# A change to a kernel

A Trainium2 kernel in raw Bass. Each change is traced through the code before it is run; then its result is given, and at the end why.

## The inputs

From the reference program:

~~~python
D_MODEL = 1024
BATCH = 1
SEQ = 1024
DEPTH = 1
GRID_W = 64
CTX_LEN = 256
D_MIX = D_MODEL
GLA_WIDTH = D_MIX // 2
GLA_HEADS = 4
GLA_DV = GLA_WIDTH // GLA_HEADS
GLA_DK = GLA_DV // 2
GLA_QK = GLA_HEADS * GLA_DK
GLA_LOWRANK = 16
GLA_TAU = 16.0
GLA_CHUNK = 64
SC_WIDTH = D_MIX - GLA_WIDTH
D_FF = 2816
EPS = 1e-6
COL_K = 0
COL_V = COL_K + GLA_QK
COL_AF = COL_V + GLA_WIDTH
COL_AB = COL_AF + GLA_LOWRANK
COL_Q = COL_AB + GLA_LOWRANK
COL_OG = COL_Q + GLA_QK
COL_SB = COL_OG + GLA_WIDTH
COL_SC = COL_SB + SC_WIDTH
COL_SX = COL_SC + SC_WIDTH
D_IN = COL_SX + SC_WIDTH
RWKV_HEAD = 64
RWKV_HEADS = 8
RWKV_DIM = RWKV_HEADS * RWKV_HEAD
W_LORA = 64
A_LORA = 64
G_LORA = 128
DECAY_SCALE = math.exp(-0.5)
LNX_EPS = 64e-5
ATT_HEADS = 8
ATT_KV_HEADS = 2
ATT_HEAD = 64
ATT_DIM = ATT_HEADS * ATT_HEAD
KV_DIM = ATT_KV_HEADS * ATT_HEAD
WINDOW = 128
BLOCK = 128
NEG_INF = -1e30
N_EXPERTS = 16
CAPACITY_FACTOR = 2
EXPERT_FF = 1024
NORM_EPS = 1e-6
_drawn_inputs = setup_inputs
def setup_inputs(seed=0):
    out = dict(first_inputs(seed))
    for name, value in second_inputs(seed + 1).items():
        if name != "x":
            out[name + "_2"] = value
    return out
def setup_inputs(seed=0):
    import zlib
    import numpy as np
    out = dict(_drawn_inputs(seed))
    spreads = {}
    factors = {'ctx': 2.711,
     'b_af': 3.37,
     'b_ab': 4.019,
     'g_head': 3.253,
     'b_sc': 8.0,
     'b_cf': 8.0,
     'w_up_f_2': 5.1,
     'w_up_b_2': 5.134,
     'k_k_2': 7.899,
     'k_a_2': 3.494,
     'ln_x_b_2': 8.0,
     'attn_sink_2': 8.0}
    for name, (base, spread) in spreads.items():
        noise = np.random.default_rng([zlib.crc32(name.encode()), seed]).standard_normal(out[name].shape)
        drawn = base * np.exp(spread * noise) if base else spread * noise
        out[name] = jnp.asarray(drawn.astype(out[name].dtype))
    for name, factor in factors.items():
        out[name] = (out[name] * factor).astype(out[name].dtype)
    return out
~~~

## The kernel

This version passes the check below. Parts that the changes do not touch are left out, as marked.

~~~python
from contextlib import ExitStack
import numpy as np
import concourse.bass as bass
import concourse.mybir as mybir
F32 = mybir.dt.float32
F32R = mybir.dt.float32r
U32 = mybir.dt.uint32
ALU = mybir.AluOpType
ACT = mybir.ActivationFunctionType
AX = mybir.AxisListType.X
P = 128
KB = 1024
# ... lines 13 to 15 left out
TT, CTT = T // P, CT // P
# ... lines 17 to 19 left out
LOWR = 16
# ... lines 21 to 26 left out
GRID_W = 64
GRID_H = T // GRID_W
C_K, C_V, C_AF, C_Q = 0, 256, 768, 800
C_OG, C_SB, C_SC, C_SX = 1056, 1568, 2080, 2592
RD, RH, RN = 512, 8, 64
# ... lines 32 to 36 left out
AH, AKV, ADH, WIN = 8, 2, 64, 128
NE, CAP, EF = 16, 128, 1024
NEG = -1e30
LEVELS = 7
M_ID, M_UI, M_US, M_LI, M_LS, M_BO, M_LO = 0, 1, 2, 3, 4, 5, 6
M_UP = M_LO + LEVELS
# ... lines 43 to 46 left out
    low = [(r >> (l + 1) == c >> (l + 1)) & ((r >> l) % 2 == 1) & ((c >> l) % 2 == 0) for l in range(LEVELS)]
# ... lines 48 to 64 left out
        at = 0
# ... lines 66 to 73 left out
    def __init__(self, nc, dram):
        self.nc, self.dram, self.stages = nc, dram, 0
        self.psum = nc.alloc_psum_tensor("psum", [P, 8, 512], F32)
        self.masks = self.at("masks", 0, [P, N_MASKS, P])
        self.pcol = self.at("param_columns", 10.5, [P, 3 * P])
        self.x = self.at("x_stream", 44, [P, TT, D])
    def at(self, name, kb, shape, dtype=F32):
        return self.nc.alloc_sbuf_tensor_at(name, shape, dtype, offset=Core.FIRST + int(kb * KB))
# ... lines 82 to 88 left out
    def mask(self, m):
        return self.masks[:, m, :]
# ... lines 91 to 94 left out
    def __init__(self, core, name):
        self.core, self.nc, self.name = core, core.nc, name
# ... lines 97 to 103 left out
        before = 100 + ((n + 2) % Core.BANKS) * Core.BANK
        if n > 0:
            @opened.gpsimd
            def _(pool):
                pool.sem_clear(range(before, before + Core.BANK))
        self.b = opened
        return self
    def sem(self, name):
        assert len(self.handles) < Core.BANK
        h = self.nc.alloc_semaphore(f"{self.name}_{name}", self.first + len(self.handles))
        self.handles.append(h)
        return h
    def sems(self, *names):
        return [self.sem(n) for n in names]
# ... lines 118 to 129 left out
def high_part(nc, out, src, scale=1.0):
    return nc.scalar.activation(out, src, ACT.Copy, scale=scale)
# ... lines 132 to 139 left out
    nc, dram, ps = core.nc, core.dram, core.psum
# ... lines 141 to 149 left out
    core.ctx = core.at("ctx_tiles", 170, [P, CTT, D])
    core.x0 = core.at("x_tiles", 116, [P, TT, D])
# ... lines 152 to 161 left out
        def _(pool):
            nc.gpsimd.memset(rows[:], 0.0).then_inc(zeroed, 1)
            nc.gpsimd.memset(ones[:], 1.0).then_inc(zeroed, 1)
# ... lines 165 to 262 left out
def stage_norm_turn(core, name, jobs, scratch_kb, store=None, load=()):
    nc, ps = core.nc, core.psum
# ... lines 265 to 272 left out
        rows_in, squares, root_in, rooted, inverse, scaled, normed, turned = s.sems(
            "rows_in", "squares", "root_in", "rooted", "inverse", "scaled", "normed", "turned")
# ... lines 275 to 340 left out
        def _(pool):
            for t, (_, _, shift, _, _) in enumerate(tiles):
                if shift is not None:
                    pool.wait_ge(scaled, t + 1)
                    nc.gpsimd.tensor_tensor(hbuf[:, t % 2], hbuf[:, t % 2], shift, ALU.add).then_inc(normed, 1)
# ... lines 346 to 368 left out
def stage_project_mix(core):
    nc, dram, ps = core.nc, core.dram, core.psum
    w_in = dram["w_in"][0]
    NT = CTT + TT
# ... lines 373 to 378 left out
    low = core.low = core.at("gate_low", 186, [2 * LOWR, NT * P])
# ... lines 380 to 385 left out
        part = core.hT_ctx if t0 < CT else core.hT_x
# ... lines 387 to 539 left out
def stage_gates(core):
    nc, dram, ps = core.nc, core.dram, core.psum
    NT = CTT + TT
# ... lines 543 to 546 left out
    pl = core.pl = core.at("chunk_decay", 10, [P, 4, NT])
# ... lines 548 to 559 left out
        def _(pool):
            nc.gpsimd.memset(wg[:], 0.0).then_inc(zeroed, 1)
            nc.gpsimd.memset(reset[:], 1.0).then_inc(zeroed, 1)
            pool.wait_ge(zeroed, 2)
            nc.gpsimd.memset(reset.ap().rearrange("p (c t) -> p c t", t=CH)[:, :, 0:1], 0.0).then_inc(zeroed, 1)
        @s.b.sync
        def _(sp):
            sp.wait_ge(zeroed, 1)
            sp.dma_start(wg[0:LOWR, 0, :], dram["w_af"][0]).then_inc(w_in, 16)
            sp.dma_start(wg[LOWR:2 * LOWR, 1, :], dram["w_ab"][0]).then_inc(w_in, 16)
# ... lines 570 to 640 left out
    nc, ps = core.nc, core.psum
# ... lines 642 to 644 left out
    kh = core.at("k_hat", 36, [P, 4, P])
    khT = core.at("k_hat_tm", 38, [P, 4, P])
    att = core.at("scores", 40, [P, 2, 4, P])
    vs = core.at("v_chunk", 112, [P, 2, GV])
# ... lines 649 to 652 left out
        zeroed, kh_done, v_staged, qk_staged, turned, khT_done, att_mm, att_done, o_mm, s_mm, s_done, o_out = s.sems(
            "zeroed", "kh_done", "v_staged", "qk_staged", "turned", "khT_done", "att_mm", "att_done", "o_mm", "s_mm",
            "s_done", "o_out")
# ... lines 656 to 678 left out
            def take_turned():
                nc.scalar.activation(khT[:], ps[:, 2, :].rearrange("p (u t) -> p u t", u=4), ACT.Copy
                                     ).then_inc(khT_done, 1)
# ... lines 682 to 748 left out
            def turn():
                for u in U:
                    ins = nc.tensor.transpose(ps[:, 2, u * P:(u + 1) * P], kh[:, u], core.mask(M_ID))
                ins.then_inc(turned, 1)
# ... lines 753 to 802 left out
    nc, ps = core.nc, core.psum
# ... lines 804 to 810 left out
        gain_in, summed, squared, order, rooted, gated, scaled, done, turned, out_done = s.sems(
            "gain_in", "summed", "squared", "order", "rooted", "gated", "scaled", "done", "turned", "out_done")
        @s.b.sync
        def _(sp):
            sp.dma_start(gain[:], dram_row(core.dram["g_head"], DV)).then_inc(gain_in, 16)
        @s.b.gpsimd
        def _(pool):
            pool.wait_ge(gain_in, 16)
            for t in range(TT):
                o = og[:, t].rearrange("p (h n) -> p h n", n=DV)
                nc.gpsimd.tensor_tensor(o, o, gain.ap().unsqueeze(1).to_broadcast([P, NH, DV]), ALU.mult
                                        ).then_inc(gated, 1)
# ... lines 823 to 870 left out
    nc, ps = core.nc, core.psum
# ... lines 872 to 882 left out
        x_in, high, low, used, y_mm, squared, order, rooted, taken, added, stored = s.sems(
            "x_in", "high", "low", "used", "y_mm", "squared", "order", "rooted", "taken", "added", "stored")
# ... lines 885 to 955 left out
            def _(pool):
                pool.wait_ge(x_in, 16)
                for t in range(TT):
                    pool.wait_ge(taken, t + 1)
                    nc.gpsimd.tensor_tensor(x[:, t], x[:, t], y[:], ALU.add).then_inc(added, 1)
# ... lines 961 to 985 left out
def stage_ffn_up(core, hT):
    nc, dram, ps = core.nc, core.dram, core.psum
# ... lines 988 to 996 left out
    with Stage(core, "ffn_up") as s:
        w_in = [s.sem(f"w_in{m}") for m in range(2)]
        high = [s.sem(f"high{m}") for m in range(2)]
        low = [s.sem(f"low{m}") for m in range(2)]
        zeroed, u_mm, g_mm, u_out, order, conv_done, silu_done, ff_done = s.sems(
# ... lines 1002 to 1014 left out
        def _(pe):
            def products(i, before):
# ... lines 1017 to 1029 left out
        def _(pool):
            for j in range(2):
                nc.gpsimd.memset(pad[j][:], 0.0).then_inc(zeroed, 1)
# ... lines 1033 to 1060 left out
        def _(dve):
# ... lines 1062 to 1064 left out
            def conv(i, before, j):
                n, p = i * 2 + (j - 1), 1 - j
                dve.wait_ge(u_out, i * 2 + j)
                for tap in range(9):
                    r, c = divmod(tap, 3)
                    src = pad[p][:, r:r + GRID_H, c:c + GRID_W]
# ... lines 1071 to 1097 left out
    dram = core.dram
    stage_modulation(core)
    rows = core.rows
    core.hT_x = (core.at("mix_x_high", 84, [P, KD, T], F32R), core.at("mix_x_low", 44, [P, KD, T], F32R))
    core.hT_ctx = (core.at("mix_ctx_high", 76, [P, KD, CT], F32R), core.at("mix_ctx_low", 12, [P, KD, CT], F32R))
# ... lines 1103 to 1111 left out
    core.hT2 = (core.at("ffn_high", 132, [P, KD, T], F32R), core.at("ffn_low", 164, [P, KD, T], F32R))
    stage_norm_turn(core, "norm2", [(core.x, TT, rows[:, R_G2], rows[:, R_SH2], core.hT2, 0)], 80)
    stage_ffn_up(core, core.hT2)
    core.x2 = core.at("x_after_ffn", 132, [P, TT, D])
    stage_into_stream(core, "ffn_down", FB, lambda k, g: core.ff[:, k, g * 512:g * 512 + 512],
                      dram["w_down"][0], 164, 180, 12, 196, core.x2, dram["stream"], rows[:, R_GP2], dram["stream"])
def stage_attention_project(core, hT):
    nc, dram, ps = core.nc, core.dram, core.psum
# ... lines 1120 to 1126 left out
    with Stage(core, "att_in") as s:
# ... lines 1128 to 1161 left out
        def _(pool):
            nc.gpsimd.memset(kd[:, :, 0:P], 0.0)
            nc.gpsimd.memset(kd[:, :, P + T:], 0.0)
            nc.gpsimd.memset(v[:, 0], 0.0)
            nc.gpsimd.memset(v[:, TT + 1], 0.0).then_inc(padded, 1)
        @s.b.scalar
        def _(act):
            for n in range(NB):
                act.wait_ge(mm, n + 1)
                dst, scale = (q[:, n], ADH ** -0.5) if n < 4 else (kd[:, n - 4, P:P + T], 1.0)
                nc.scalar.activation(dst, flat[:, 1024 * (n % 4):1024 * (n % 4) + T], ACT.Copy, scale=scale
                                     ).then_inc(out, 1)
        @s.b.vector
        def _(dve):
            for t in range(TT):
                dve.wait_ge(v_mm, t + 1)
                nc.vector.tensor_copy(v[:, t + 1], ps[:, t, 0:P]).then_inc(v_out, 1)
def stage_attention(core):
    nc, dram, ps = core.nc, core.dram, core.psum
# ... lines 1181 to 1190 left out
    with Stage(core, "att") as s:
# ... lines 1192 to 1201 left out
        def _(sp):
            sp.dma_start(bias[:], dram["alibi"]).then_inc(bias_in, 16)
            sp.dma_start(sink[:], dram["attn_sink_2"].to_broadcast([P, AH])).then_inc(sink_in, 16)
# ... lines 1205 to 1278 left out
        def _(dve):
            dve.wait_ge(bias_in, 16)
            dve.wait_ge(sink_in, 16)
            def work(i, before, edge):
# ... lines 1283 to 1307 left out
                for g in range(2):
# ... lines 1309 to 1320 left out
                    nc.vector.tensor_tensor(y[:, 0, 256 * g:256 * g + 256].rearrange("p (h n) -> p h n", h=H),
                                            ps[:, 6, 0:256].rearrange("p (h n) -> p h n", h=H),
                                            stat[:, g, DEN].unsqueeze(2).to_broadcast([P, H, ADH]), ALU.mult
                                            ).then_inc(y_done, 1)
            blocks(dve, work)
def shifted(dst, src, core, block, act, dve, got, half, done, n):
    nc = core.nc
    def on_scalar():
        nc.scalar.activation(dst, src, ACT.Copy, scale=core.keep[:, bass.ds(block, 1)]).then_inc(got, 1)
    def on_vector():
        dve.wait_ge(got, n + 1)
        nc.vector.scalar_tensor_tensor(out=dst[:, 1:T], in0=src[:, 0:T - 1],
                                       scalar=core.pcol[:, bass.ds(block + PCOL["mu_prev_2"], 1)],
                                       in1=dst[:, 1:T], op0=ALU.mult, op1=ALU.add).then_inc(half, 1)
        dve.wait_ge(half, n + 1)
        nc.vector.scalar_tensor_tensor(out=dst[:, 0:T - 1], in0=src[:, 1:T],
# ... lines 1337 to 1342 stand in the diff
    low = core.lows = core.at("rwkv_low", 124, [P, 3, T])
    core.keep = core.at("shift_keep", 10, [P, 16])
    core.one_ka = core.at("one_minus_ka", 10.0625, [P, 4])
    core.yrT = core.at("rwkv_out_cm", 108, [P, 4, T])
    m4 = core.mask4 = core.at("mask_products", 136, [P, 2, 4, P])
    reset = core.reset = core.at("scan_reset", 140, [P, 2, T])
    w = [core.at(f"w_low{n}", 44 + 4 * n, [P, KD, P]) for n in range(3)]
    with Stage(core, "low") as s:
# ... lines 1351 to 1356 stand in the diff
        @s.b.sync
# ... lines 1358 to 1363 stand in the diff
                pe.wait_ge(w_in[n], 16)
                for h in range(2):
                    for k in range(KD):
                        ins = nc.tensor.matmul(ps[:, 2 * n + h, :], w[n][:, k], hT[:, k, 512 * h:512 * h + 512],
                                               start=(k == 0), stop=(k == KD - 1))
                ins.then_inc(mm, 1)
        @s.b.scalar
        def _(act):
            act.wait_ge(keep_done, 1)
            for n in range(3):
                act.wait_ge(mm, n + 1)
                parts[n][0]()
            for n in range(2):
                act.wait_ge(shift, n + 1)
                nc.scalar.activation(low[:, n], low[:, n], funcs[n]).then_inc(act_done, 1)
        @s.b.vector
        def _(dve):
            c = PCOL["mu_prev_2"]
            nc.vector.tensor_tensor(core.keep[:, 0:RB], core.pcol[:, c:c + RB], core.pcol[:, c + RB:c + 2 * RB],
                                    ALU.add).then_inc(keep_half, 1)
# ... lines 1384 to 1395 left out
        def _(pool):
            nc.gpsimd.memset(reset[:], 1.0).then_inc(ones_done, 1)
            pool.wait_ge(ones_done, 1)
            r = reset.ap().rearrange("p d (c t) -> p d c t", t=CH)
            nc.gpsimd.memset(r[:, 0, :, 0:1], 0.0).then_inc(ones_done, 1)
            nc.gpsimd.memset(r[:, 1, :, CH - 1:CH], 0.0).then_inc(ones_done, 1)
def stage_rwkv_prepare(core, hT, pr):
    nc, dram, ps = core.nc, core.dram, core.psum
    flat = ps.ap().rearrange("p b n -> p (b n)")
    bank2 = lambda n: flat[:, 1024 * n:1024 * n + T]
    src = core.src = core.at("chunk_operands", 148, [P, 2, 4, T])
    vc = core.vc = core.at("v_cm", 180, [P, T])
    bonus = core.bonus = core.at("bonus", 184, [P, T])
    pl = core.pl2 = core.at("pair_chunk_decay", 199, [P, 2, TT])
# ... lines 1410 to 1419 left out
    with Stage(core, "prep") as s:
        w_in = [s.sem(f"w_in{n}") for n in range(3)]
        up_in, rkv_mm, w_mm, a_mm, got, half, shift, sg_done, a_done = s.sems(
# ... lines 1423 to 1431 left out
        def _(sp):
            for n in range(3):
                sp.dma_start(w[n][:], weight_columns(dram["w_in_2"][0], pr * P + n * RD, P)).then_inc(w_in[n], 16)
            for m, lower in enumerate(("w_up", "a_up")):
                for d, side in enumerate("fb"):
                    sp.dma_start(up[64 * d:64 * d + 64, m], dram[f"{lower}_{side}_2"][0][:, bass.ds(pr * P, P)]
                                 ).then_inc(up_in, 16)
# ... lines 1439 to 1494 left out
        def _(pool):
            for d in range(2):
                pool.wait_ge(scan_done, d + 1)
                nc.gpsimd.tensor_tensor(src[:, d, 0], b[d][:], sg[d][:], ALU.subtract).then_inc(diff_done, 1)
                pool.wait_ge(kk_done, 1)
                pool.wait_ge(a_done, d + 1)
                nc.gpsimd.tensor_tensor(src[:, d, 3], a[d][:], kk[:], ALU.mult).then_inc(akk_done, 1)
        @s.b.vector
        def _(dve):
# ... lines 1504 to 1517 left out
            for d in range(2):
# ... lines 1519 to 1522 left out
                nc.vector.tensor_tensor(src[:, d, 2], src[:, d, 2], k[:], ALU.mult).then_inc(kd_done, 1)
            dve.wait_ge(kd_done, 2)
            nc.vector.tensor_tensor(t1[:], src[:, 0, 2], src[:, 1, 2], ALU.add).then_inc(sum_kd, 1)
# ... lines 1526 to 1528 left out
            for d in range(2):
                dve.wait_ge(bar_exp, d + 1)
                dve.wait_ge(kk_done, 1)
                nc.vector.tensor_tensor(src[:, d, 0], kk[:], e[:], ALU.mult).then_inc(bar_used, 1)
                dve.wait_ge(p_exp, d + 1)
                end = CH - 1 if d == 0 else 0
                nc.vector.tensor_copy(pl[:, d], src[:, d, 1].rearrange("p (c t) -> p c t", t=CH)[:, :, end]
                                      ).then_inc(pl_done, 1)
                dve.wait_ge(pl_done, d + 1)
                nc.vector.tensor_tensor(src[:, d, 1], src[:, d, 1], r[:], ALU.mult).then_inc(p_used, 1)
                dve.wait_ge(m_exp, d + 1)
                dve.wait_ge(akk_done, d + 1)
                nc.vector.tensor_tensor(src[:, d, 2:4], src[:, d, 2:4], e.ap().unsqueeze(1).to_broadcast([P, 2, T]),
                                        ALU.mult).then_inc(m_used, 1)
# ... lines 1543 to 1607 stand in the diff
                ins = nc.tensor.transpose(ps[:, t // 4, (t % 4) * P:(t % 4 + 1) * P], core.vc[:, t * P:(t + 1) * P],
                                          core.mask(M_ID))
            ins.then_inc(vt_mm, 1)
# ... lines 1611 to 1829 stand in the diff
    G = 2 * TT
    sq = core.at("pair_squares", 44, [P, TT, P])
# ... lines 1832 to 1834 left out
    col = lambda name: core.pcol[:, bass.ds(pr + PCOL[name], 1)]
    by_head = lambda a: a.ap().rearrange("p t (h n) -> p (t h) n", n=RN)
    with Stage(core, "pair_out") as s:
# ... lines 1838 to 1846 stand in the diff
            dve.wait_ge(summed, 1)
            nc.vector.reduce_sum(stat[:, 0], by_head(yf), axis=AX).then_inc(order, 1)
            dve.wait_ge(order, 1)
            nc.vector.tensor_scalar(stat[:, 0], stat[:, 0], 1.0 / RN, None, ALU.mult).then_inc(order, 1)
            dve.wait_ge(order, 2)
            nc.vector.tensor_tensor(by_head(yf), by_head(yf), stat[:, 0].unsqueeze(2).to_broadcast([P, G, RN]),
                                    ALU.subtract).then_inc(centred, 1)
# ... lines 1854 to 1856 left out
            nc.vector.tensor_scalar(stat[:, 1], stat[:, 1], 1.0 / RN, LNX_EPS, ALU.mult, ALU.add).then_inc(order, 1)
# ... lines 1858 to 1863 left out
            nc.vector.tensor_tensor(cm[:], cm[:], core.bonus[:], ALU.add).then_inc(with_bonus, 1)
# ... lines 1865 to 1869 left out
        def _(act):
# ... lines 1871 to 1875 left out
            act.wait_ge(turned, 1)
# ... lines 1877 to 1879 left out
        def _(pe):
# ... lines 1881 to 1886 left out
            for t in range(TT):
                ins = nc.tensor.transpose(ps[:, t // 4, (t % 4) * P:(t % 4 + 1) * P], yf[:, t], core.mask(M_ID))
            ins.then_inc(turned, 1)
def rwkv_pairs(core, hT):
# ... lines 1891 to 1897 stand in the diff
    mt = core.merged = core.at("merged_cm", 124, [P, KD, T])
    hT_split = (core.at("mixers_high", 44, [P, KD, T], F32R), core.at("mixers_low", 76, [P, KD, T], F32R))
# ... lines 1900 to 1903 left out
    core.g_ffn = core.at("gain_ffn", ROW_FFN, [P, D])
    core.g_final = core.at("gain_final", ROW_FINAL, [P, D])
    mixers = (core.yrT, core.yaT)
    with Stage(core, "merge") as s:
        wp_in = [s.sem(f"wp_in{j}") for j in range(2)]
        passed_sp = s.sem("passed_sp")
        wg_in, row_in, h_high, h_low, high, low, g_mm, p_mm, g_out, parts, order = s.sems(
# ... lines 1911 to 2004 left out
def stage_router(core, hT):
    nc, dram, ps = core.nc, core.dram, core.psum
# ... lines 2007 to 2013 left out
    core.vals = core.at("expert_values", 15, [P, NE])
    core.idx = core.at("expert_tokens", 15.25, [P, NE], U32)
    with Stage(core, "router") as s:
        w_in, x_out, mm, order, exp_done, aff_done, turned, affT_done, found, placed, cut, number, back_mm, done = s.sems(
# ... lines 2018 to 2020 left out
        def _(sp):
            sp.dma_start(wr[:], dram["w_router_2"][0].rearrange("(k p) n -> p k n", p=P)).then_inc(w_in, 16)
            sp.dma_start(dram["stream"].rearrange("(t p) d -> p t d", p=P), core.x[:]).then_inc(x_out, 16)
            sp.wait_ge(x_out, 16)
# ... lines 2025 to 2040 left out
        def _(act):
            act.wait_ge(order, 2)
            nc.scalar.activation(aff[:], aff[:], ACT.Exp).then_inc(exp_done, 1)
# ... lines 2044 to 2074 left out
def stage_experts(core):
    nc, dram, ps = core.nc, core.dram, core.psum
# ... lines 2077 to 2081 left out
    hT = core.at("hidden_turned", 64, [P, KD, P])
# ... lines 2083 to 2085 left out
    with Stage(core, "experts") as s:
        w_in = [s.sem(f"w_in{n}") for n in range(6)]
        x_in = [s.sem(f"x_in{j}") for j in range(2)]
        idx_done, x_turned, xT_done, gu_mm, silu_done, hid_done, h_turned, hT_done, w_used, ys_done, y_mm, added = s.sems(
# ... lines 2090 to 2099 left out
        def _(sp):
            def load(i, before, last):
                for j in range(2):
                    for n, name in enumerate(names):
# ... lines 2104 to 2106 left out
                        half = n // 2 if n < 4 else n - 4
                        src = dram[f"exp_w_{name}_2"][0][bass.ds(i * 2 + j, 1)].rearrange(
# ... lines 2109 to 2180 left out
        def _(act):
# ... lines 2182 to 2186 left out
            def work(i, before, last):
                for j in range(2):
# ... lines 2189 to 2196 left out
                    nc.scalar.activation(ys[:, j], ps[:, 6:8, :].rearrange("p b n -> p (b n)"), ACT.Copy,
                                         scale=core.vals[:, bass.ds(i * 2 + j, 1)]).then_inc(ys_done, 1)
# ... lines 2199 to 2217 left out
    nc, dram, x = core.nc, core.dram, core.x
# ... lines 2219 to 2257 left out
def second_block(core):
    dram = core.dram
    hT = core.at("mixers_hT", 76, [P, KD, T])
    core.g_mix = core.at("gain_mix", ROW_MIX, [P, D])
# ... lines 2262 to 2270 left out
    hT = core.at("moe_hT", 76, [P, KD, T])
# ... lines 2272 to 2275 left out
def kernel(**inputs):
# ... lines 2277 to 2284 left out
    dram = {name: nc.dram_tensor(f"in_{name}", a.shape, _mybir.dt.from_np(a.dtype), kind="ExternalInput").ap()
            for name, a in arrays.items()}
    dram["stream"] = nc.dram_tensor("stream", (T, D), F32, kind="Internal").ap()
    dram["hidden"] = nc.dram_tensor("hidden", (T, D), F32, kind="Internal").ap()
    dram["out"] = nc.dram_tensor("out", (1, T, D), F32, kind="ExternalOutput").ap()
    core = Core(nc, dram)
# ... lines 2291 to 2294 left out
~~~

## The check

Each version is built for the chip and then run in the instruction-level simulator with its race detector on. The run must end, and the outputs must be finite and agree with the reference within bounds. A version can fail by a data race, a semaphore race, a deadlock, NaN or inf, wrong values, a read of memory that it has not written, or a refusal by the build. The simulator fills memory that was never written with NaN and refuses most reads of bytes that still belong to an earlier tile. The race detector takes semaphore waits and drains, with what follows from them, as order. Queue order serves between TensorE's matmuls and transposes, except in the row-tile case below; on another engine it does not order a compute instruction's write after an earlier compute instruction's read, whatever the distance. It also counts as data races, when nothing orders them, two engines on one PSUM bank and 32-partition quadrant, reads included; two matmuls from different row tiles of one tiling mode into one bank and quadrant; and two Pool instructions in which different Q7 cores both read or both write the same 16 partitions, the cores being counted from each operand's start partition. A wait on an engine's compute instruction covers its earlier compute instructions. Most reads of SBUF or PSUM bytes last written under another tensor's name are refused, padding included.

## Change 1, to the kernel above

~~~diff
--- before.py
+++ after.py
@@ -1337,6 +1337,8 @@
                                        scalar=core.pcol[:, bass.ds(block + PCOL["mu_next_2"], 1)],
                                        in1=dst[:, 0:T - 1], op0=ALU.mult, op1=ALU.add).then_inc(done, 1)
     return on_scalar, on_vector
+def hT_in_dram(core):
+    return core.dram["hidden"].rearrange("(k p) t -> p k t", p=P)
 def stage_rwkv_low(core, hT):
     nc, dram, ps = core.nc, core.dram, core.psum
     flat = ps.ap().rearrange("p b n -> p (b n)")
@@ -1351,6 +1353,7 @@
         w_in = [s.sem(f"w_in{n}") for n in range(3)]
         keep_half, keep_done, mm, got, half, shift, act_done, const_done, ones_done = s.sems(
             "keep_half", "keep_done", "mm", "got", "half", "shift", "act_done", "const_done", "ones_done")
+        hT_out = s.sem("hT_out")
         funcs = (ACT.Sigmoid, ACT.Tanh, None)
         parts = [shifted(low[:, n], flat[:, 1024 * n:1024 * n + T], core, 12 + n, nc.scalar, nc.vector,
                          got, half, shift, n) for n in range(3)]
@@ -1358,6 +1361,8 @@
         def _(sp):
             for n in range(3):
                 sp.dma_start(w[n][:], weight_columns(dram["w_in_2"][0], (12 + n) * P, P)).then_inc(w_in[n], 16)
+            sp.dma_start(hT_in_dram(core), hT[:]).then_inc(hT_out, 16)
+            sp.wait_ge(hT_out, 16)
         @s.b.tensor
         def _(pe):
             for n in range(3):
@@ -1543,65 +1548,43 @@
                 if d == 0:
                     dve.wait_ge(dots_mm, 1)
                     nc.vector.tensor_tensor(bonus[:], bank2(0), vc[:], ALU.mult).then_inc(bonus_done, 1)
-class Step:
-    def __init__(self, m, base):
-        self.m, self.base, self.half = m, base, base % 2
-    def v(self, per, plus=0):
-        if self.m is None:
-            return self.base * per + plus
-        return self.m * (2 * per) + (self.base * per + plus)
-    def tile(self, d):
-        if d == 0:
-            return self.v(1)
-        return (TT - 1 - self.base) if self.m is None else self.m * -2 + (TT - 1 - self.base)
-    def back(self, n):
-        return None if self.m is None and self.base < n else Step(self.m, self.base - n)
-def chunk_steps(eng, front, both, last):
-    front(Step(None, 0))
-    both(Step(None, 1))
-    with eng.Fori(0, TT // 2 - 1) as m:
-        both(Step(m, 2))
-        both(Step(m, 3))
-    last(Step(None, TT - 1))
 def stage_rwkv_chunks(core):
     nc, ps, src = core.nc, core.psum, core.src
     yd = core.yd = [core.at(f"pair_out{d}", 28 + 4 * d, [P, TT, P]) for d in range(2)]
     vt = core.at("v_pair_tm", 36, [P, TT, P])
-    khT = core.at("hats_turned", 40, [P, 2, 2, 2, P])
-    am = core.at("masked_products", 44, [P, 2, 2, 2, 4, P])
-    xs = core.at("operands_staged", 60, [P, 2, 2, 4, P])
-    tt = core.at("inverse", 68, [P, 2, 2, 4, P])
-    ym = core.at("inverse_step", 190, [P, 2, 2, P])
-    kh = core.at("hats", 192, [P, 2, 2, P])
-    vs = core.at("v_staged", 194, [P, 2, 2, P])
+    am = core.at("masked_products", 40, [P, 4, 2, 2, 4, P])
+    khT = core.at("hats_turned", 72, [P, 4, 2, 2, P])
+    ym = core.at("inverse_step", 80, [P, 2, 2, 2, P])
+    kh = core.at("hats", 84, [P, 2, 2, 2, P])
+    tts = core.at("inverse", 88, [P, 4, 2, 4, P])
     rhs = core.at("u_rhs", 196, [P, 2, 2, RN])
     nu = core.at("minus_u", 197, [P, 2, 2, RN])
     z = core.at("pair_state", 198, [P, 2, RN])
     pl = core.pl2
     MKK, ARK, MKB, ARB = range(4)
     L = LEVELS - 1
+    HEADS, DIRS = range(2), range(2)
+    half_rows = [slice(64 * h, 64 * h + 64) for h in HEADS]
+    def chunk(n, d):
+        return n if d == 0 else TT - 1 - n
+    def operand(n, d, h, kind):
+        c = chunk(n, d)
+        return src[half_rows[h], d, kind, c * P:(c + 1) * P]
+    def tt(n, d):
+        return tts[:, n % 4, d]
+    def chain_bank(n, d):
+        return 4 + 2 * (n % 2) + d
     with Stage(core, "chunks") as s:
-        (vt_mm, vt_out, z_zero, xs_staged, vs_staged, am_mm, am_done, kh_done, kh_mm, khT_done, mkb_mm, t_part,
-         t_done, iy_mm, iy_done, it_mm, rhs_mm, rhs_done, u_mm, u_done, y_mm, y_out, z_mm, z_done) = s.sems(
-            "vt_mm", "vt_out", "z_zero", "xs_staged", "vs_staged", "am_mm", "am_done", "kh_done", "kh_mm",
-            "khT_done", "mkb_mm", "t_part", "t_done", "iy_mm", "iy_done", "it_mm", "rhs_mm", "rhs_done", "u_mm",
-            "u_done", "y_mm", "y_out", "z_mm", "z_done")
-        @s.b.gpsimd
-        def _(pool):
-            def front(n):
-                two = n.back(2)
-                if two is not None:
-                    pool.wait_ge(y_mm, two.v(1, 1))
-                for d in range(2):
-                    ins = nc.gpsimd.tensor_copy(xs[:, n.half, d], src[:, d, :, bass.ds(n.tile(d) * P, P)])
-                ins.then_inc(xs_staged, 1)
-                if two is not None:
-                    pool.wait_ge(z_mm, two.v(1, 1))
-                for d in range(2):
-                    ins = nc.gpsimd.tensor_copy(vs[:, n.half, d:d + 1], vt[:, bass.ds(n.tile(d), 1), :])
-                ins.then_inc(vs_staged, 1)
-            pool.wait_ge(vt_out, 1)
-            chunk_steps(pool, front, front, lambda n: None)
+        (vt_mm, vt_out, z_zero, am_mm, am_done, kh_done, turned, khT_done, t_part, rhs_mm, rhs_done, u_mm, u_done,
+         y_mm, y_out, z_mm, z_done) = s.sems(
+            "vt_mm", "vt_out", "z_zero", "am_mm", "am_done", "kh_done", "turned", "khT_done", "t_part", "rhs_mm",
+            "rhs_done", "u_mm", "u_done", "y_mm", "y_out", "z_mm", "z_done")
+        t_done, iy_mm, iy_done, it_mm = ([s.sem(f"{name}{j}") for j in range(2)]
+                                         for name in ("t_done", "iy_mm", "iy_done", "it_mm"))
+        def t_count(n, l, d):
+            return n // 2 * (2 * L + 2) + 2 * l + d + 1
+        def level_count(n, l, d):
+            return n // 2 * (2 * L) + 2 * (l - 1) + d + 1
         @s.b.tensor
         def _(pe):
             for t in range(TT):
@@ -1611,219 +1594,218 @@
             pe.wait_ge(vt_out, 1)
             pe.wait_ge(z_zero, 1)
             def products(n):
-                one = n.back(1)
-                pe.wait_ge(xs_staged, n.v(1, 1))
-                for d in range(2):
-                    if one is not None or d:
-                        pe.wait_ge(am_done, n.v(2, d))
-                    for h in range(2):
-                        a = slice(64 * h, 64 * h + 64)
-                        right = xs[a, n.half, d, 0:2].rearrange("p k t -> p (k t)")
-                        nc.tensor.matmul(ps[:, h, 0:256], xs[a, n.half, d, 2], right, start=True, stop=True)
-                        ins = nc.tensor.matmul(ps[:, h, 256:512], xs[a, n.half, d, 3], right, start=True, stop=True)
+                for d in DIRS:
+                    if n or d:
+                        pe.wait_ge(am_done, 2 * n + d)
+                    for h in HEADS:
+                        for part, kind in enumerate((2, 3)):
+                            out = ps[:, h, 256 * part:256 * part + 256].rearrange("p (k t) -> p k t", k=2)
+                            ins = nc.tensor.matmul(out, operand(n, d, h, kind), operand(n, d, h, slice(0, 2)),
+                                                   start=True, stop=True)
                     ins.then_inc(am_mm, 1)
-                pe.wait_ge(kh_done, n.v(1, 1))
-                for d in range(2):
-                    if one is not None:
-                        pe.wait_ge(iy_done, n.v(2 * L, d - 1))
+            def turn(n):
+                for d in DIRS:
+                    pe.wait_ge(kh_done, n + 1)
+                    pe.wait_ge(am_done, 2 * n + d + 1)
+                    if n >= 2:
+                        pe.wait_ge(t_done[n % 2], t_count(n - 2, L, d))
+                    b = chain_bank(n, d)
                     for m in range(2):
-                        ins = nc.tensor.transpose(ps[:, 4 + d, 256 + P * m:256 + P * m + P], kh[:, d, m],
-                                                  core.mask(M_ID))
-                    ins.then_inc(kh_mm, 1)
-                for d in range(2):
-                    pe.wait_ge(am_done, n.v(2, d + 1))
-                    if one is not None:
-                        pe.wait_ge(t_done, n.v(2 * L + 2, d - 1))
-                    for h in range(2):
-                        ins = nc.tensor.transpose(ps[:, 6 + d, P * h:P * h + P], am[:, n.half, d, h, MKB],
-                                                  core.mask(M_ID))
-                    ins.then_inc(mkb_mm, 1)
-            def level(n, l):
-                for d in range(2):
-                    pe.wait_ge(t_done, n.v(2 * L + 2, 2 * l + d - 1))
-                    if l == 1:
-                        pe.wait_ge(khT_done, n.v(2, d + 1))
-                    for h in range(2):
-                        ins = nc.tensor.matmul(ps[:, 4 + d, P * h:P * h + P], am[:, n.half, d, h, MKB],
-                                               tt[:, n.half, d, h], start=True, stop=True)
-                    ins.then_inc(iy_mm, 1)
-                for d in range(2):
-                    pe.wait_ge(iy_done, n.v(2 * L, 2 * l + d - 1))
-                    for h in range(2):
+                        nc.tensor.transpose(ps[:, b, 256 + P * m:256 + P * m + P], kh[:, n % 2, d, m], core.mask(M_ID))
+                    for h in HEADS:
+                        ins = nc.tensor.transpose(ps[:, b, P * h:P * h + P], am[:, n % 4, d, h, MKB], core.mask(M_ID))
+                    ins.then_inc(turned, 1)
+            def level(n, l, second):
+                for d in DIRS:
+                    b = chain_bank(n, d)
+                    if not second:
+                        pe.wait_ge(t_done[n % 2], t_count(n, l - 1, d))
+                        if l == 1:
+                            pe.wait_ge(khT_done, 2 * n + d + 1)
+                        for h in HEADS:
+                            ins = nc.tensor.matmul(ps[:, b, P * h:P * h + P], am[:, n % 4, d, h, MKB], tt(n, d)[:, h],
+                                                   start=True, stop=True)
+                        ins.then_inc(iy_mm[n % 2], 1)
+                        continue
+                    pe.wait_ge(iy_done[n % 2], level_count(n, l, d))
+                    for h in HEADS:
                         if l < L:
-                            nc.tensor.matmul(ps[:, 6 + d, P * h:P * h + P], tt[:, n.half, d, 2 + h], ym[:, d, h],
+                            nc.tensor.matmul(ps[:, b, P * h:P * h + P], tt(n, d)[:, 2 + h], ym[:, n % 2, d, h],
                                              start=True, stop=True)
-                        ins = nc.tensor.matmul(ps[:, 6 + d, 256 + P * h:256 + P * h + P], ym[:, d, h],
-                                               tt[:, n.half, d, 2 + h], start=True, stop=True)
-                    ins.then_inc(it_mm, 1)
+                        ins = nc.tensor.matmul(ps[:, b, 256 + P * h:256 + P * h + P], ym[:, n % 2, d, h],
+                                               tt(n, d)[:, 2 + h], start=True, stop=True)
+                    ins.then_inc(it_mm[n % 2], 1)
             def right_side(n):
-                one = n.back(1)
-                if one is not None:
-                    pe.wait_ge(z_done, n.v(1))
-                    pe.wait_ge(y_out, n.v(1))
-                pe.wait_ge(vs_staged, n.v(1, 1))
-                for d in range(2):
-                    for h in range(2):
-                        a = slice(64 * h, 64 * h + 64)
+                if n:
+                    pe.wait_ge(z_done, n)
+                    pe.wait_ge(y_out, n)
+                for d in DIRS:
+                    for h in HEADS:
                         out = ps[:, 2 + h, RN * d:RN * d + RN]
-                        nc.tensor.matmul(out, xs[a, n.half, d, 0], z[a, d], start=True, stop=False)
-                        ins = nc.tensor.matmul(out, am[:, n.half, d, h, MKK], vs[:, n.half, d, a], start=False, stop=True)
+                        nc.tensor.matmul(out, operand(n, d, h, 0), z[half_rows[h], d], start=True, stop=False)
+                        ins = nc.tensor.matmul(out, am[:, n % 4, d, h, MKK], vt[:, chunk(n, d), half_rows[h]],
+                                               start=False, stop=True)
                 ins.then_inc(rhs_mm, 1)
             def solve(n):
-                pe.wait_ge(rhs_done, n.v(1, 1))
-                pe.wait_ge(t_done, n.v(2 * L + 2, 2 * L + 2))
-                for d in range(2):
-                    for h in range(2):
+                pe.wait_ge(rhs_done, n + 1)
+                pe.wait_ge(t_done[n % 2], t_count(n, L, 1))
+                for d in DIRS:
+                    for h in HEADS:
                         at = 256 + RN * (2 * d + h)
-                        ins = nc.tensor.matmul(ps[:, 2, at:at + RN], tt[:, n.half, d, 2 + h], rhs[:, h, d],
+                        ins = nc.tensor.matmul(ps[:, 2, at:at + RN], tt(n, d)[:, 2 + h], rhs[:, h, d],
                                                start=True, stop=True)
                 ins.then_inc(u_mm, 1)
             def outputs(n):
-                pe.wait_ge(u_done, n.v(1, 1))
-                for d in range(2):
-                    for h in range(2):
-                        a = slice(64 * h, 64 * h + 64)
+                pe.wait_ge(u_done, n + 1)
+                for d in DIRS:
+                    for h in HEADS:
                         out = ps[:, 2 + h, P + RN * d:P + RN * d + RN]
-                        nc.tensor.matmul(out, xs[a, n.half, d, 1], z[a, d], start=True, stop=False)
-                        nc.tensor.matmul(out, am[:, n.half, d, h, ARK], vs[:, n.half, d, a], start=False, stop=False)
-                        ins = nc.tensor.matmul(out, am[:, n.half, d, h, ARB], nu[:, d, h], start=False, stop=True)
+                        nc.tensor.matmul(out, operand(n, d, h, 1), z[half_rows[h], d], start=True, stop=False)
+                        nc.tensor.matmul(out, am[:, n % 4, d, h, ARK], vt[:, chunk(n, d), half_rows[h]],
+                                         start=False, stop=False)
+                        ins = nc.tensor.matmul(out, am[:, n % 4, d, h, ARB], nu[:, d, h], start=False, stop=True)
                 ins.then_inc(y_mm, 1)
-                for d in range(2):
-                    for h in range(2):
-                        a = slice(64 * h, 64 * h + 64)
+                for d in DIRS:
+                    for h in HEADS:
+                        a = half_rows[h]
                         out = ps[a, 3, 256 + RN * d:256 + RN * d + RN]
-                        nc.tensor.matmul(out, khT[:, n.half, d, 0, a], vs[:, n.half, d, a], start=True, stop=False)
-                        ins = nc.tensor.matmul(out, khT[:, n.half, d, 1, a], nu[:, d, h], start=False, stop=True)
+                        nc.tensor.matmul(out, khT[:, n % 4, d, 0, a], vt[:, chunk(n, d), a], start=True, stop=False)
+                        ins = nc.tensor.matmul(out, khT[:, n % 4, d, 1, a], nu[:, d, h], start=False, stop=True)
                 ins.then_inc(z_mm, 1)
-            def front(n):
+            for n in range(0, TT, 2):
                 products(n)
+                products(n + 1)
+                turn(n)
+                turn(n + 1)
                 for l in range(1, L + 1):
-                    level(n, l)
-            def both(n):
-                one = n.back(1)
-                products(n)
-                right_side(one)
-                level(n, 1)
-                solve(one)
-                level(n, 2)
-                outputs(one)
-                for l in range(3, L + 1):
-                    level(n, l)
-            def last(n):
+                    for second in (False, True):
+                        level(n, l, second)
+                        level(n + 1, l, second)
+                    if n:
+                        (right_side, solve, outputs)[(l - 1) % 3](n - 2 + (l - 1) // 3)
+            for n in (TT - 2, TT - 1):
                 right_side(n)
                 solve(n)
                 outputs(n)
-            chunk_steps(pe, front, both, last)
         @s.b.scalar
         def _(act):
             act.wait_ge(vt_mm, 1)
             nc.scalar.activation(vt.ap().rearrange("p t n -> p (t n)"), ps[:, 0:2, :].rearrange("p b n -> p (b n)"),
                                  ACT.Copy).then_inc(vt_out, 1)
-            def front(n):
-                one = n.back(1)
-                if one is not None:
-                    act.wait_ge(kh_mm, n.v(2))
-                for d in range(2):
-                    ins = nc.scalar.activation(kh[:, d], src[:, d, 2:4, bass.ds(n.tile(d) * P, P)], ACT.Copy,
-                                               scale=pl[:, d, bass.ds(n.tile(d), 1)])
+            def hats(n):
+                if n >= 2:
+                    act.wait_ge(turned, 2 * (n - 1))
+                for d in DIRS:
+                    c = chunk(n, d)
+                    ins = nc.scalar.activation(kh[:, n % 2, d], src[:, d, 2:4, c * P:(c + 1) * P], ACT.Copy,
+                                               scale=pl[:, d, c:c + 1])
                 ins.then_inc(kh_done, 1)
-                two = n.back(2)
-                for d in range(2):
-                    act.wait_ge(kh_mm, n.v(2, d + 1))
-                    if two is not None and d == 0:
-                        act.wait_ge(z_mm, two.v(1, 1))
-                    nc.scalar.activation(khT[:, n.half, d], ps[:, 4 + d, 256:512].rearrange("p (m t) -> p m t", m=2),
-                                         ACT.Copy).then_inc(khT_done, 1)
+            def take_turned(n):
+                for d in DIRS:
+                    act.wait_ge(turned, 2 * n + d + 1)
+                    if n >= 4 and d == 0:
+                        act.wait_ge(z_mm, n - 3)
+                    nc.scalar.activation(khT[:, n % 4, d], ps[:, chain_bank(n, d), 256:512].rearrange(
+                        "p (m t) -> p m t", m=2), ACT.Copy).then_inc(khT_done, 1)
             def back(n):
-                one = n.back(1)
-                act.wait_ge(rhs_mm, n.v(1, 1))
-                if one is not None:
-                    act.wait_ge(u_mm, n.v(1))
+                act.wait_ge(rhs_mm, n + 1)
+                if n:
+                    act.wait_ge(u_mm, n)
                 nc.scalar.activation(rhs[:], ps[:, 2:4, 0:P].rearrange("p h (d n) -> p h d n", d=2), ACT.Copy
                                      ).then_inc(rhs_done, 1)
-                act.wait_ge(u_mm, n.v(1, 1))
-                if one is not None:
-                    act.wait_ge(z_mm, n.v(1))
+                act.wait_ge(u_mm, n + 1)
+                if n:
+                    act.wait_ge(z_mm, n)
                 nc.scalar.activation(nu[:], ps[:, 2, 256:512].rearrange("p (d h n) -> p d h n", d=2, h=2), ACT.Copy,
                                      scale=-1.0).then_inc(u_done, 1)
-                act.wait_ge(z_mm, n.v(1, 1))
-                for d in range(2):
-                    out = yd[d][:, bass.ds(n.tile(d), 1), :].rearrange("p a (h n) -> p (a h) n", h=2)
+                act.wait_ge(z_mm, n + 1)
+                for d in DIRS:
+                    out = yd[d][:, chunk(n, d), :].rearrange("p (h n) -> p h n", h=2)
                     ins = nc.scalar.activation(out, ps[:, 2:4, P + RN * d:P + RN * d + RN], ACT.Copy)
                 ins.then_inc(y_out, 1)
-            def both(n):
-                front(n)
-                back(n.back(1))
-            chunk_steps(act, front, both, back)
+            for n in range(0, TT, 2):
+                hats(n)
+                hats(n + 1)
+                take_turned(n)
+                take_turned(n + 1)
+                if n:
+                    back(n - 2)
+                    back(n - 1)
+            back(TT - 2)
+            back(TT - 1)
         @s.b.vector
         def _(dve):
             nc.vector.memset(z[:], 0.0).then_inc(z_zero, 1)
-            def start(n):
-                one, two = n.back(1), n.back(2)
-                for d in range(2):
-                    dve.wait_ge(am_mm, n.v(2, d + 1))
-                    if two is not None and d == 0:
-                        dve.wait_ge(y_mm, two.v(1, 1))
-                    nc.vector.tensor_tensor(am[:, n.half, d].rearrange("p h k t -> p h (k t)"), ps[:, 0:2, :],
+            def mask_products(n):
+                for d in DIRS:
+                    dve.wait_ge(am_mm, 2 * n + d + 1)
+                    if n >= 4 and d == 0:
+                        dve.wait_ge(y_mm, n - 3)
+                    nc.vector.tensor_tensor(am[:, n % 4, d].rearrange("p h k t -> p h (k t)"), ps[:, 0:2, :],
                                             core.mask4[:, d:d + 1].rearrange("p a k t -> p a (k t)").to_broadcast(
                                                 [P, 2, 512]), ALU.mult).then_inc(am_done, 1)
-                for d in range(2):
-                    low = (M_LO, M_UP)
-                    dve.wait_ge(am_done, n.v(2, d + 1))
+            def start(n):
+                low = (M_LO, M_UP)
+                for d in DIRS:
+                    dve.wait_ge(am_done, 2 * n + d + 1)
                     nc.vector.scalar_tensor_tensor(
-                        out=tt[:, n.half, d, 2:4], in0=am[:, n.half, d, :, MKB], scalar=-1.0,
+                        out=tt(n, d)[:, 2:4], in0=am[:, n % 4, d, :, MKB], scalar=-1.0,
                         in1=core.masks[:, low[1 - d]:low[1 - d] + 1, :].to_broadcast([P, 2, P]),
                         op0=ALU.mult, op1=ALU.mult)
-                    dve.wait_ge(mkb_mm, n.v(2, d + 1))
+                    dve.wait_ge(turned, 2 * n + d + 1)
                     nc.vector.scalar_tensor_tensor(
-                        out=tt[:, n.half, d, 0:2], in0=ps[:, 6 + d, 0:256].rearrange("p (h t) -> p h t", h=2),
+                        out=tt(n, d)[:, 0:2], in0=ps[:, chain_bank(n, d), 0:256].rearrange("p (h t) -> p h t", h=2),
                         scalar=-1.0, in1=core.masks[:, low[d]:low[d] + 1, :].to_broadcast([P, 2, P]),
                         op0=ALU.mult, op1=ALU.mult).then_inc(t_part, 1)
-                    dve.wait_ge(t_part, n.v(2, d + 1))
-                    nc.vector.tensor_tensor(tt[:, n.half, d], tt[:, n.half, d],
-                                            core.masks[:, M_ID:M_ID + 1, :].to_broadcast([P, 4, P]), ALU.add
-                                            ).then_inc(t_done, 1)
-            def level(n, l):
-                for d in range(2):
+                    dve.wait_ge(t_part, 2 * n + d + 1)
+                    nc.vector.tensor_tensor(tt(n, d), tt(n, d), core.masks[:, M_ID:M_ID + 1, :].to_broadcast([P, 4, P]),
+                                            ALU.add).then_inc(t_done[n % 2], 1)
+            def mask_level(n, l):
+                for d in DIRS:
                     m = (M_LO, M_UP)[d] + l
-                    dve.wait_ge(iy_mm, n.v(2 * L, 2 * l + d - 1))
-                    if l > 1 or n.back(1) is not None:
-                        dve.wait_ge(it_mm, n.v(2 * L, 2 * l + d - 3))
-                    nc.vector.tensor_tensor(ym[:, d], ps[:, 4 + d, 0:256].rearrange("p (h t) -> p h t", h=2),
+                    dve.wait_ge(iy_mm[n % 2], level_count(n, l, d))
+                    if l > 1 or n >= 2:
+                        dve.wait_ge(it_mm[n % 2], level_count(n, l - 1, d))
+                    nc.vector.tensor_tensor(ym[:, n % 2, d],
+                                            ps[:, chain_bank(n, d), 0:256].rearrange("p (h t) -> p h t", h=2),
                                             core.masks[:, m:m + 1, :].to_broadcast([P, 2, P]), ALU.mult
-                                            ).then_inc(iy_done, 1)
-                for d in range(2):
-                    dve.wait_ge(it_mm, n.v(2 * L, 2 * l + d - 1))
-                    dve.wait_ge(t_done, n.v(2 * L + 2, 2 * l + d - 1))
+                                            ).then_inc(iy_done[n % 2], 1)
+            def join(n, l):
+                for d in DIRS:
+                    dve.wait_ge(it_mm[n % 2], level_count(n, l, d))
+                    dve.wait_ge(t_done[n % 2], t_count(n, l - 1, d))
                     a = slice(0, 4) if l < L else slice(2, 4)
-                    nc.vector.tensor_tensor(tt[:, n.half, d, a], tt[:, n.half, d, a],
-                                            ps[:, 6 + d, a.start * P:512].rearrange("p (k t) -> p k t", t=P),
-                                            ALU.subtract).then_inc(t_done, 1)
+                    nc.vector.tensor_tensor(tt(n, d)[:, a], tt(n, d)[:, a], ps[:, chain_bank(n, d), a.start * P:512]
+                                            .rearrange("p (k t) -> p k t", t=P), ALU.subtract).then_inc(t_done[n % 2], 1)
             def state(n):
-                dve.wait_ge(z_mm, n.v(1, 1))
-                if n.back(1) is not None:
-                    dve.wait_ge(z_done, n.v(1))
-                dve.wait_ge(y_out, n.v(1, 1))
-                for d in range(2):
-                    ins = nc.vector.scalar_tensor_tensor(out=z[:, d], in0=z[:, d], scalar=pl[:, d, bass.ds(n.tile(d), 1)],
+                dve.wait_ge(z_mm, n + 1)
+                if n:
+                    dve.wait_ge(z_done, n)
+                dve.wait_ge(y_out, n + 1)
+                for d in DIRS:
+                    c = chunk(n, d)
+                    ins = nc.vector.scalar_tensor_tensor(out=z[:, d], in0=z[:, d], scalar=pl[:, d, c:c + 1],
                                                          in1=ps[:, 3, 256 + RN * d:256 + RN * d + RN],
                                                          op0=ALU.mult, op1=ALU.add)
                 ins.then_inc(z_done, 1)
-            def front(n):
+            dve.wait_ge(z_zero, 1)
+            for n in range(0, TT, 2):
+                mask_products(n)
+                mask_products(n + 1)
+                if n >= 4:
+                    state(n - 3)
                 start(n)
+                start(n + 1)
                 for l in range(1, L + 1):
-                    level(n, l)
-            def both(n):
-                start(n)
-                level(n, 1)
-                level(n, 2)
-                level(n, 3)
-                state(n.back(1))
-                for l in range(4, L + 1):
-                    level(n, l)
-            dve.wait_ge(z_zero, 1)
-            chunk_steps(dve, front, both, state)
-def stage_rwkv_out(core, pr):
+                    mask_level(n, l)
+                    mask_level(n + 1, l)
+                    if l == 4 and n:
+                        state(n - 2)
+                    join(n, l)
+                    join(n + 1, l)
+            for n in (TT - 3, TT - 2, TT - 1):
+                state(n)
+def stage_rwkv_out(core, hT, pr):
     nc, dram, ps = core.nc, core.dram, core.psum
     flat = ps.ap().rearrange("p b n -> p (b n)")
     yf, yb = core.yd
@@ -1838,9 +1820,12 @@
         gup_in, g_mm, summed, squared, order, rooted, centred, scaled, turned, cm_out, with_bonus, done = s.sems(
             "gup_in", "g_mm", "summed", "squared", "order", "rooted", "centred", "scaled", "turned", "cm_out",
             "with_bonus", "done")
+        hT_in = s.sem("hT_in")
         @s.b.sync
         def _(sp):
             sp.dma_start(gup[:], dram["g_up_2"][0][:, bass.ds(pr * P, P)]).then_inc(gup_in, 16)
+            sp.dma_start(hT[:], hT_in_dram(core)).then_inc(hT_in, 16)
+            sp.wait_ge(hT_in, 16)
         @s.b.vector
         def _(dve):
             nc.vector.tensor_tensor(yf[:], yf[:], yb[:], ALU.add).then_inc(summed, 1)
@@ -1891,7 +1876,7 @@
     with core.nc.Fori(0, RH // 2) as pr:
         stage_rwkv_prepare(core, hT, pr)
         stage_rwkv_chunks(core)
-        stage_rwkv_out(core, pr)
+        stage_rwkv_out(core, hT, pr)
 ROW_MIX, ROW_FFN, ROW_FINAL = 12, 28, 32
 def stage_merge(core, hT):
     nc, dram, ps = core.nc, core.dram, core.psum
~~~

### Trace

1. The diff, hunk by hunk.
   - `hT_in_dram` is a view of `dram["hidden"]`.
   - `stage_rwkv_low` gains semaphore `hT_out` and a store of hT.
   - `class Step` and `chunk_steps` go. `stage_rwkv_chunks` gets a new SBUF map: `am` 40, `khT` 72, `ym` 80, `kh` 84, `tts` 88. The Pool staging (`xs`, `vs`) is removed. The semaphores are renamed, and t/iy/it are split by chunk parity.
   - PE: `turn` puts both kinds of transpose into `chain_bank` 4 to 7, and the levels of two chunks interleave.
   - ACT: `hats`, `take_turned`, `back`. DVE: `mask_products`, `start`, `mask_level`, `join`, `state`.
   - `stage_rwkv_out` takes hT and reloads it under `hT_in`. `rwkv_pairs` passes hT.

2. Is hT's save sound? hidden is (1024, 1024), and `"(k p) t -> p k t"` gives [128, 8, 1024], hT's own shape. `sp.wait_ge(hT_out, 16)` waits for the full count, which by the Trainium skill's DMA page means all data has landed. PE only reads hT in that stage. The other users of `hidden` lie in omitted lines.

3. What does the new map overwrite?
   - am: 4·2·2·4·128·4 = 32 KiB, 40 to 72.
   - khT: 8 KiB, 72 to 80.
   - ym: 4 KiB, 80 to 84.
   - kh: 4 KiB, 84 to 88.
   - tts: 16 KiB, 88 to 104.

   hT occupies 76 to 108, so it is clobbered in every pair. `sp.dma_start(hT[:], hT_in_dram(core))` rewrites all of it under hT's own name, with a wait. Could `pair_out`'s own tensors lie there? Before the change hT had to survive that stage for the next pair, so they do not. vt ends at 40, yrT begins at 108 and src at 148, so there is no other overlap.

4. Does the semaphore bank hold? The chunks stage has 17 names plus 4·2 = 25, against 24 before. `assert len(self.handles) < Core.BANK` has a bound in an omitted line. The unchanged prep stage, however, visibly uses w_in×3, up_in, rkv_mm, w_mm, a_mm, got, half, shift, sg_done, a_done, scan_done, diff_done, kk_done, akk_done, kd_done, sum_kd, bar_exp, bar_used, p_exp, pl_done, p_used, m_exp, m_used, dots_mm and bonus_done. That is 27 handles, so 25 fit.

5. With the staging gone, are the PE operands legal? `operand(n, d, h, slice(0, 2))` is [64, 2, 128] at partition 0 or 64, and the stationary operand is [64, 128] on the same partitions. The output is 256 columns of bank h. The row tiles for h=0 and h=1 go to banks 0 and 1, so they never share one. vt is read directly as [128, 64], ordered by `pe.wait_ge(vt_out, 1)`. src is only read in this stage.

6. Banks 0 and 1. `products(0)` with d=0 follows the vt_out wait. With d=1 it waits am_done 1, and `products(1)` waits 2 and then 3. Each wait is met by the DVE read of the previous contents, and DVE reads only after am_mm. These banks alternate properly.

7. Counts, with L = 6. Per chunk, t_done of one parity rises 2 in `start` and 12 in the joins, 14 in all. `t_count(2, 0, 0)` = 15, the first increment of chunk 2. `t_count(0, 6, 1)` = 14, the last of chunk 0. iy and it rise 12 per chunk. `level_count(2, 0, 1)` = 12 + (−2) + 1 + 1 = 12, the last one of chunk 0. All agree.

8. Could it deadlock?
   - n=2: PE's `right_side(1)` at l=4 waits z_done 1. DVE's `state(0)` comes after the mask_levels of l=4, and needs z_mm 1 from `outputs(0)` at l=3 and y_out 1 from ACT's `back(0)`. PE can reach `right_side(1)` before `state(0)` has finished, and no wait leads back to it.
   - n=4: `mask_products(5)` waits y_mm 2, given by `outputs(1)` at n=2, l=6. `state(1)` precedes `start(4)`, and `right_side(2)` waits z_done 2.
   - End: states 5, 6 and 7 follow the loop, in time with `right_side(6)` and `right_side(7)`.

   Every wait can be reached.

9. Banks 2 and 3. `rhs_mm`, the ACT copy, `rhs_done`, `solve`, `u_mm`, the ACT copy, `u_done`, `outputs`, `z_mm`, the ACT copy `y_out`, and then DVE's `state`, which has `dve.wait_ge(y_out, n + 1)`. This wait keeps DVE's read of bank 3 behind ACT's read of the same bank.

10. Banks 4 to 7, where the layout changed. In the old code kh's transposes lay in bank `4 + d` for ACT and MKB's in `6 + d` for DVE. Now `turn` writes `ps[:, b, 256 + P * m:...]` and `ps[:, b, P * h:...]` with one b, and raises `turned` once. For n=0, d=0, b is 4. Who reads bank 4 next?
    - ACT: `act.wait_ge(turned, 1)`, then an activation on `ps[:, 4, 256:512]`, all 128 partitions.
    - DVE: `dve.wait_ge(turned, 1)`, then `scalar_tensor_tensor` with in0 `ps[:, 4, 0:256]`, all 128 partitions.

    Does anything order the two? `start` waits on am_done, turned and t_part, never on khT_done. `take_turned` waits on turned and, from n=4, on z_mm n−3, never on t_part or t_done of this chunk. The only place both chains meet is PE's `level(0, 1, False)`, with `t_done` and `khT_done`, after both reads. DVE's other reads of bank 4 (`mask_level`) come after iy_mm and so behind khT_done, but the read in `start` has no such cover. The columns are disjoint, which does not help: the PSUM page states that any two engines on one bank and quadrant collide, a ScalarE read with a VectorE read at disjoint columns included.

11. Does the pattern recur? n=0, d=1 does so in bank 5, n=1 in banks 6 and 7, and n=6 in banks 4 and 5. In each case the same two waits release both engines. In the middle trip n=4, z_mm 1 was met in the previous iteration and adds no order against `start(4)`.

12. Remaining places. kh's halves are reused after `turned` 2(n−1), all of turn(n−2). khT and am slots are reused after z_mm or y_mm n−3, i.e. chunk n−4. tts slot n%4 at n=4 was last read by `solve(0)`, before y_mm 1. These close.

13. Weighing. The build has no visible obstacle: operands, shapes and space hold, and the waits can all be met. The unordered ACT and DVE reads of bank 4 in the first chunk of the first pair are a race under the stated detector whatever the timing, and they are the only fault found. The values themselves would be right. The forecast is a data race in PSUM, between `take_turned` and `start`.

Verdict before the run: it fails with a data race (chance of passing: 4 in 100).

### Result

The version failed with a data race.

~~~text
PsumBankConflict: PSUM bank conflict (core 0): Activation READ(psum) and the earlier DVE READ(psum) both use PSUM bank 4, partitions 0-31, and nothing orders them: the earlier instruction is DVE instruction #1143 and engine Activation is only synchronized with DVE instructions through #1140.
Prior Instruction I-10570 : DVE TensorScalarPtr wait:S[chunks_turned]>=1 out=[dt.float32@inverse_9170_set:[[4096, 128], [1, 256]]] in=[dt.float32@psum_set+2048:[[4096, 128], [1, 256]], -1, dt.float32@masks_49_set+768:[[2560, 128], [0, 2], [1, 128]]] op0=AluOpType.mult reverse0=False op1=AluOpType.mult reverse1=False apply_transpose=False is_tensor_scalar_addr=False is_scalar_tensor_tensor=True is_tensor_tensor_scan=False negate_second_output=False  update:S[chunks_t_part]++1
Current Instruction I-10432 : ACT Activation wait:S[chunks_turned]>=1 out=[dt.float32@hats_turned_9167_set:[[2048, 128], [1, 256]]] in=[dt.float32@psum_set+2304:[[4096, 128], [1, 256]], 0, 1, 0] func=ActivationFunctionType.Copy  update:S[chunks_khT_done]++1
~~~

## Trying a fix

Step 10 found it: DVE #1143 (I-10570) reads bank 4 at psum+2048 in `start`, Activation I-10432 reads psum+2304 in `take_turned`, both released by `chunks_turned` 1; Activation is synchronized only through DVE #1140. The DVE read needs a wait on `khT_done` for its chunk and direction.

~~~diff
--- before.py
+++ after.py
@@ -1754,4 +1754,5 @@
                         op0=ALU.mult, op1=ALU.mult)
                     dve.wait_ge(turned, 2 * n + d + 1)
+                    dve.wait_ge(khT_done, 2 * n + d + 1)
                     nc.vector.scalar_tensor_tensor(
                         out=tt(n, d)[:, 0:2], in0=ps[:, chain_bank(n, d), 0:256].rearrange("p (h t) -> p h t", h=2),
~~~

`khT_done` rises once per chunk and direction, so count 2n+d+1 puts each DVE read behind the ACT read of the same bank, in banks 4 to 7 alike. `take_turned(n)` needs `turned` and at most `z_mm` n-3, neither of which depends on `start(n)`, so no cycle forms. No space or semaphore is added. What remains is a fault the first race hid, perhaps in left-out lines around the reload of `hT`. Chance of passing: 88 in 100.

The patched version passed the check.

The run confirms that `dve.wait_ge(khT_done, 2 * n + d + 1)` closes the race, with no deadlock; on a chip the patched version was not run. It cures the fault by putting the two reads of one bank in a fixed order. The DVE read now also stands behind what ACT issues before its own read, such as `hats(n + 1)` for an even n. "The DVE read needs a wait on `khT_done`" is too narrow: `turn` could also hold the MKB transposes until `khT_done`, under a semaphore of their own.

## Why change 1 failed

The deciding rule is in the check's text and the Trainium skill's PSUM page: two engines on one bank and quadrant conflict where nothing orders them, reads included. The old kernel kept the readers of the two kinds of transposes apart by bank: ACT read kh's in `4 + d` and DVE read MKB's in `6 + d`.

On a chip, overlapping reads would raise `PSUM_COLLISION`, mostly with wrong data, as the page measured for a ScalarE read with a VectorE read. This kernel on a chip is not run.

The trace in hindsight. The forecast was right, and step 10, which decided it, holds: it found the bank, the wait value and the missing order before the run.

Step 2 left the other users of `hidden` open, step 3 inferred the layout of `pair_out` from hT's old survival, and step 4 could not see the bound `Core.BANK` and used the 27 handles visible in the prep stage instead. The patched version keeps all three arrangements and passes, so the check has no objection there, nor to the wait order of steps 8 and 12. The run showed no second fault.

To carry over. When a change merges two engines' PSUM inputs into one bank and 32-partition quadrant and gives them one semaphore, check that something orders one engine's read after the other's completion, even where both only read disjoint columns.
